# A change to a kernel

A Trainium2 kernel in raw Bass for eight cores. Each change is traced through the code before it is run; then its result is given, and at the end why.

## The inputs

From the reference program:

~~~python
D_MODEL = 1024
BATCH = 16
SEQ = 2048
DEPTH = 2
N_META = 16
HEAD_DIM = 64
N_Q_HEADS = D_MODEL // HEAD_DIM
N_KV_HEADS = N_Q_HEADS // 4
GQA_GROUP = N_Q_HEADS // N_KV_HEADS
WINDOW = 128
BLOCK = 128
POOL_WINDOWS = (2, 4, 8, 16)
N_POOL_GROUPS = len(POOL_WINDOWS)
POOL_GROUP_DIM = D_MODEL // N_POOL_GROUPS
D_FF = ((8 * D_MODEL // 3 + 255) // 256) * 256
N_MIXERS = 2
N_ATTN_LAYERS = (DEPTH + 1) // N_MIXERS
N_POOL_LAYERS = DEPTH // N_MIXERS
QKV_DIM = (N_Q_HEADS + 2 * N_KV_HEADS) * HEAD_DIM
RMS_EPS = 1e-6
NEG_INF = -1e30
kernel_name = 'hybrid_window_gqa_multiscale_pool_macaron'
def setup_inputs(seed: int = 0) -> dict:
    key = jax.random.key(seed)
    ks = jax.random.split(key, 16)
    nrm = jax.random.normal
    f32 = jnp.float32
    return {
        'x': nrm(ks[0], (BATCH, SEQ, D_MODEL), f32),
        'meta_tokens': nrm(ks[1], (N_META, D_MODEL), f32),
        'ffn_norm': 1.0 + 0.02 * nrm(ks[2], (DEPTH, 2, D_MODEL), f32),
        'w_gate_up': nrm(ks[3], (DEPTH, 2, D_MODEL, 2 * D_FF), f32) * D_MODEL ** -0.5,
        'w_down': nrm(ks[4], (DEPTH, 2, D_FF, D_MODEL), f32) * D_FF ** -0.5,
        'mixer_norm': 1.0 + 0.02 * nrm(ks[5], (DEPTH, D_MODEL), f32),
        'w_qkv': nrm(ks[6], (N_ATTN_LAYERS, D_MODEL, QKV_DIM), f32) * D_MODEL ** -0.5,
        'q_norm': 1.0 + 0.02 * nrm(ks[7], (N_ATTN_LAYERS, HEAD_DIM), f32),
        'k_norm': 1.0 + 0.02 * nrm(ks[8], (N_ATTN_LAYERS, HEAD_DIM), f32),
        'sink_logit': nrm(ks[9], (N_ATTN_LAYERS, N_Q_HEADS), f32),
        'w_o': nrm(ks[10], (N_ATTN_LAYERS, N_Q_HEADS * HEAD_DIM, D_MODEL), f32) * (N_Q_HEADS * HEAD_DIM) ** -0.5,
        'w_pool_in': nrm(ks[11], (N_POOL_LAYERS, D_MODEL, D_MODEL), f32) * D_MODEL ** -0.5,
        'w_pool_group': nrm(ks[12], (N_POOL_LAYERS, N_POOL_GROUPS, POOL_GROUP_DIM, POOL_GROUP_DIM), f32) * POOL_GROUP_DIM ** -0.5,
        'pool_scale': 1.0 + 0.02 * nrm(ks[13], (N_POOL_LAYERS, D_MODEL), f32),
        'w_pool_out': nrm(ks[14], (N_POOL_LAYERS, D_MODEL, D_MODEL), f32) * D_MODEL ** -0.5,
    }
~~~

## The kernel

This version passes the check below. Parts that the changes do not touch are left out, as marked.

~~~python
import numpy as np
from contextlib import ExitStack
import concourse.bass as bass
import concourse.mybir as mybir
from concourse.bass_utils import run_bass_kernel_spmd
F32 = mybir.dt.float32
BF16 = mybir.dt.bfloat16
AF = mybir.ActivationFunctionType
ALU = mybir.AluOpType
AX = mybir.AxisListType
D = 1024
SEQ = 2048
NM = 16
L = SEQ + NM
KC = 8
NJ = 22
EPS = 1e-6
MASKED = -1.0e7
SLOPES = [2.0 ** (-8.0 * (h + 1) / 16.0) for h in range(16)]
class Buf:
    __slots__ = ("name", "w", "prev", "r", "lo", "hi", "ov", "grp", "excl")
    def __init__(self, name, lo=None, hi=None, grp=None, excl=False):
        self.name = name
        self.excl = excl
        self.w = []
        self.prev = set()
        self.r = []
        self.grp = grp
        self.lo = lo
        self.hi = hi
        self.ov = []
# ... lines 32 to 44 left out
        self.end = None
        self.done = False
PRIO = {"C": 0, "Q": 5, "MW": 1, "MQ": 1, "MT": 4, "ML": 1, "MS": 2, "M": 3, "N": 4, "NL": 5, "R": 6, "S": 7, "W": 8, "WS": 10, "F": 9}
SEMLAT = 0.15
DMARATE = 240e3
DMALAT = 4.0
MWRATE = 45e3
LEAD = {("dve", "F"): 0.3, ("act", "F"): 0.3}
class Rec:
    def __init__(self):
        self.ops = []
        self.tag = ""
        self.bufs = []
        self.semkeys = []
    def buf(self, name, lo=None, size=None, grp=None, excl=False):
        b = Buf(name, lo, None if lo is None else lo + size, grp, excl)
        if lo is not None:
            for o in self.bufs:
                if o.lo < b.hi and b.lo < o.hi and (grp is None or o.grp != grp):
                    o.ov.append(b)
                    b.ov.append(o)
            self.bufs.append(b)
        return b
    def _add(self, eng, thr, fn, dur, reads, writes, sem, inc, nbytes, also):
        idx = len(self.ops)
        deps = set()
# ... lines 71 to 97 left out
        return op
    def op(self, eng, thr, fn, dur, reads=(), writes=(), also=False):
        return self._add(eng, thr, fn, dur, reads, writes, eng, 1, 0, also)
    def dma(self, eng, thr, semkey, items, nbytes, reads=(), writes=(), also=False):
        if semkey not in self.semkeys:
            self.semkeys.append(semkey)
        dur = (0.6 if eng == "pool" else 0.06) * len(items)
        return self._add(eng, thr, items, dur, reads, writes, semkey, 16 * len(items), nbytes, also)
    def place(self):
# ... lines 107 to 111 left out
        free = {e: 0.0 for e in ("pe", "act", "dve", "pool", "sp")}
# ... lines 113 to 171 left out
        return order
    def emit(self, order, block, semobj, last):
        ops = self.ops
        def run(e, h):
            known = {}
            for o in order[e]:
                need = {}
                for d in o.deps:
                    p = ops[d]
                    if p.eng == e and e == "pe" and p.sem == "pe":
                        continue
                    if need.get(p.sem, 0) < p.val:
                        need[p.sem] = p.val
                for s, v in need.items():
                    if known.get(s, 0) < v:
                        known[s] = v
                        h.wait_ge(semobj[s], v)
                if o.nbytes:
                    for dst, src in o.fn:
                        h.dma_start(out=dst, in_=src).then_inc(semobj[o.sem], 16)
                else:
                    o.fn(h).then_inc(semobj[o.sem], 1)
        @block.sync
        def _(h):
            run("sp", h)
            for s, v in last.items():
                h.wait_ge(semobj[s], v)
        @block.tensor
        def _(h):
            run("pe", h)
        @block.scalar
        def _(h):
            run("act", h)
        @block.vector
        def _(h):
            run("dve", h)
        @block.gpsimd
        def _(h):
            run("pool", h)
def t_pe(*ns):
    return sum(n / 2400.0 + 0.003 for n in ns)
def t_dve(n):
    return 0.16 + n / 960.0
def t_act(n):
    return 0.2 + n / 1200.0
KS = 4
JS = [(0, 4), (4, 8), (8, 12), (12, 17), (17, 22)]
# ... lines 219 to 221 left out
def subtiles(tiles):
    t0 = tiles[0][0]
    if t0 == 0:
        return [(0, 144), (144, 256), (400, 256), (656, 256), (912, 128)]
    return [(t0 + i, 256) for i in range(0, 1024, 256)]
def blocks_of(t0, t1):
    return [(b, a, n) for b, a, n in [(0, 0, 16)] + [(i + 1, 16 + 128 * i, 128) for i in range(16)] if t0 <= a < t1]
def build_program(ffns=4):
    nc = bass.Bass("TRN2", target_bir_lowering=False, dynamic_dma_scratch_size=8192)
    def din(name, shape):
        return nc.dram_tensor(name, list(shape), F32, kind="ExternalInput").ap()
# ... lines 233 to 248 left out
    outT = nc.dram_tensor("outT", [2, 128, KC, SEQ], F32, kind="ExternalOutput").ap()
    hd = [[nc.dram_tensor("h%d_%d" % (k, s), [128, KC, L], F32, kind="Internal").ap() for s in range(2)] for k in range(5)]
    qd = [nc.dram_tensor("q_%d" % s, [17, 128, D], BF16, kind="Internal").ap() for s in range(2)]
    wgu_c = nc.dram_tensor("wgu_c", [4, 128, NJ, 2048], BF16, kind="Internal").ap()
    wd_c = nc.dram_tensor("wd_c", [4, 128, KC, NJ * 128], BF16, kind="Internal").ap()
    mix_c = {k: nc.dram_tensor("c_" + k, [128, KC, n], BF16, kind="Internal").ap() for k, n in (("wq", D), ("wkv", 512), ("wo", D), ("wi", D), ("wp", D))}
    R = Rec()
    with ExitStack() as st:
        ent = st.enter_context
        TOT = 220928
        sb = ent(nc.sbuf_tensor("sb", [128, TOT // 4], F32))
        ps = ent(nc.psum_tensor("ps", [128, 8, 512], F32))
        def carve(off, nbytes, dt=F32):
            a = sb[:, off // 4:(off + nbytes) // 4]
            return a.bitcast(BF16) if dt == BF16 else a
        class Area:
            def __init__(self, base):
                self.at = base
            def take(self, nbytes, dt=F32):
                off = self.at
                self.at += (nbytes + 31) // 32 * 32
                assert self.at <= TOT, (self.at, TOT)
                return off, carve(off, nbytes, dt)
        ar = Area(0)
        _, CST = ar.take(832)
        _, IDF = ar.take(512)
        _, IDB = ar.take(256, BF16)
        _, ONE = ar.take(256, BF16)
# ... lines 277 to 284 left out
        invc = CST[:, 140:204].rearrange("p (g e) -> p g e", e=16)
        Bc = R.buf("cst")
        BPS = [R.buf("ps%d" % i, excl=True) for i in range(8)]
        XNo, XN = ar.take(KC * 1040 * 2, BF16)
        ACo, AC = ar.take(NJ * 1040 * 2, BF16)
        NW = 5
        Wt = [ar.take(5632, BF16) for _ in range(NW)]
        NR = 3
        Rt = [ar.take(4160) for _ in range(NR)]
        HN = (ar.take(8192)[1], R.buf("hn"))
        NT = 2
        Tt = [ar.take(2048) for _ in range(NT)]
        SQo, SQ = ar.take(4160, BF16)
        FA = (ar.take(4160)[1], R.buf("fa"))
        FS = [(ar.take(2080, BF16)[1], R.buf("fs")) for _ in range(2)]
        MC, RC, BRC = {}, {}, {}
        for k in range(5):
            for s_ in range(2):
                x = ar.take(136)[1]
                MC[(k, s_)], RC[(k, s_)] = x[:, 0:17], x[:, 17:34]
                BRC[(k, s_)] = [R.buf("rc") for _ in range(17)]
        RA = [(ar.take(32)[1], R.buf("ra")) for _ in range(2)]
        RB = [(ar.take(32)[1], R.buf("rb")) for _ in range(2)]
        BW = [R.buf("w%d" % i) for i in range(NW)]
        BR = [R.buf("r%d" % i) for i in range(NR)]
        Rt.append((SQo, carve(SQo, 4160)))
        BR.append(R.buf("r3", SQo, 4160))
        BT = [R.buf("t%d" % i) for i in range(NT)]
        BSQ = R.buf("sq", SQo, 4160)
        XNB = {}
        ACB = {}
        MIX = ar.at
        rot = {}
        def nxt(key, n):
            v = rot.get(key, 0)
            rot[key] = (v + 1) % n
            return v
        HB = {}
        def h_new(stage, s, t0, t1):
            e = (t0, t1, [R.buf("h") for _ in range(KC)])
            HB.setdefault((stage, s), []).append(e)
            return e[2]
        def h_bufs(stage, s, t0, t1, m=None):
            if stage < 0:
                return []
            out = []
            got = 0
            for a, b, bufs in HB[(stage, s)]:
                if a < t1 and t0 < b:
                    got += min(b, t1) - max(a, t0)
                    out += bufs if m is None else [bufs[m]]
            assert got == t1 - t0, (stage, s, t0, t1, got)
            return out
        def h_ap(stage, s, t0, t1):
            return xT[s, :, :, t0:t1] if stage < 0 else hd[stage][s][:, :, t0:t1]
        H1 = [(carve(MIX + 12288 * i, 8192), R.buf("h1_%d" % i, MIX + 12288 * i, 8192)) for i in range(5)]
        S1 = [(carve(MIX + 12288 * i + 8192, 4096, BF16), R.buf("s1_%d" % i, MIX + 12288 * i + 8192, 4096)) for i in range(5)]
        H1[0] = HN
        for i in range(5):
# ... lines 344 to 351 left out
        def stats(key, t0, t1, acc, bacc, bk, thr):
            bl = blocks_of(t0, t1)
            mc, rc, brc = MC[key], RC[key], [BRC[key][b] for b, _, _ in bl]
            def mm(h):
                for i, (b, a, n) in enumerate(bl):
                    ins = h.matmul(ps[:n, bk, 500 + i:501 + i], lhsT=acc[:, a - t0:a - t0 + n], rhs=ONE[:, 0:1], start=True, stop=True)
                return ins
            R.op("pe", thr, mm, 0.07 * len(bl) + 0.1, reads=[bacc, Bc], writes=[BPS[bk]])
            for i0, i1 in ([(0, 1)] if bl[0][2] == 16 else []) + [(sum(x[2] == 16 for x in bl), len(bl))]:
                if i0 < i1:
# ... lines 362 to 365 left out
                    R.op("pool", thr, lambda h, i0=i0, i1=i1, n=n, b=b: h.tensor_tensor(
                        out=rc[:n, b:b + i1 - i0], in0=mc[:n, b:b + i1 - i0], in1=nhalf[:n, :].to_broadcast([n, i1 - i0]), op=ALU.pow),
                        0.6 + 0.17 * (i1 - i0), reads=brc[i0:i1] + [Bc], writes=brc[i0:i1])
        def square_add(m, src, bsrc, n, acc, ring, name, thr):
            a_, ba = acc
            if m == 0:
                R.op("act", thr, lambda h: h.activation(out=a_[:, :n], in_=src, func=AF.Square), t_act(n), reads=[bsrc], writes=[ba])
                return None
            q_, bq = ring[nxt(name, 2)]
            R.op("act", thr, lambda h: h.activation(out=q_[:, :n], in_=src, func=AF.Square), t_act(n), reads=[bsrc], writes=[bq])
            o_, bo = (a_, ba) if m < KC - 1 else (q_, bq)
            R.op("pool", thr, lambda h: h.tensor_tensor(out=o_[:, :n], in0=a_[:, :n], in1=q_[:, :n], op=ALU.add), 0.25 + 0.00145 * n, reads=[ba, bq], writes=[bo])
            return q_, bq
# ... lines 379 to 388 left out
            def mt(h):
                for b, n, lo, hi, at in todo:
                    v = rc[:n, b:b + 1].to_broadcast([n, 128])
                    if hi - lo == n:
                        ins = h.transpose(ps[:, bk, at:at + n], v, IDF[:n, :n])
                    else:
                        ins = h.matmul(ps[:, bk, at:at + hi - lo], lhsT=v, rhs=IDF[:n, lo:hi], start=True, stop=True)
                return ins
            R.op("pe", thr, mt, 0.22 * len(todo), reads=[BRC[key][x[0]] for x in todo] + [Bc], writes=[BPS[bk]])
        def rms_rows(Sv, n, bk, thr, bsq, kc=1):
# ... lines 399 to 403 left out
            rb, brb = RB[i]
            def mm(h):
                for j, (a, w) in enumerate(blk):
                    for k in range(kc):
                        ins = h.matmul(ps[:w, bk, 508 + j:509 + j], lhsT=Sv[:, k, a:a + w], rhs=ONE[:, 0:1], start=(k == 0), stop=(k == kc - 1))
                return ins
# ... lines 410 to 414 left out
            def mt(h):
                for j, (a, w) in enumerate(blk):
                    ins = h.transpose(ps[:, bk, a:a + w], rb[:w, j:j + 1].to_broadcast([w, 128]), IDF[:w, :w])
                return ins
# ... lines 419 to 421 left out
        BWC = {}
        def load_w(key, w, n, src, copy, leave, reads=()):
            W_ = Wt[w][1][:, 0:n]
            if key in BWC:
                R.dma("pool", "W", "w%d" % w, [(W_, copy)], 128 * n * 2, reads=[BWC[key]], writes=[BW[w]])
                return
            R.dma("pool", "W", "w%d" % w, [(W_, src)], 128 * n * 4, reads=reads, writes=[BW[w]])
            if not leave:
                return
            BWC[key] = R.buf("wc")
            R.dma("sp", "WS", "wc%d" % w, [(copy, W_)], 128 * n * 2, reads=[BW[w]], writes=[BWC[key]])
        def ffn_unit(s, f, tiles, src, dst):
# ... lines 434 to 437 left out
            XV = XN[:, 0:KC * nt].rearrange("p (k t) -> p k t", k=KC)
            AV = AC[:, 0:NJ * nt].rearrange("p (j t) -> p j t", j=NJ)
# ... lines 440 to 464 left out
            def xbufs(a, n):
                return [bx[i] for i, (c, m) in enumerate(subs) if c < a + n and a < c + m]
            for j in range(NJ):
# ... lines 468 to 470 left out
                for ti, (a, n) in enumerate(tiles):
                    pg = nxt("gu", 2)
                    for g in range(2):
                        for k0 in range(0, KC, KS):
                            def mm(h, g=g, pg=pg, a=a, n=n, Wv=Wv, k0=k0):
                                for k in range(k0, k0 + KS):
                                    ins = h.matmul(ps[:, 2 * pg + g, :n], lhsT=Wv[:, g, k, :], rhs=XV[:, k, a - t0:a - t0 + n], start=(k == 0), stop=(k == KC - 1))
                                return ins
                            R.op("pe", "F", mm, t_pe(*[n] * KS), reads=[BW[w]] + xbufs(a, n), writes=[BPS[2 * pg + g]])
                    t = nxt("t", NT)
                    T = Tt[t][1]
# ... lines 482 to 490 left out
            for m in range(KC):
                w = nxt("w", NW)
                Wv = Wt[w][1][:, 0:2816].rearrange("p (j c) -> p j c", j=NJ)
                load_w((f, 1, m), w, 2816, wd[f, :, m, :], wd_c[f, :, m, :], f > 0)
                r = nxt("r", NR if src < 0 else NR + 1)
                Rv = Rt[r][1][:, 0:nt]
                R.dma("sp", "R", "rl%d" % r, [(Rv, h_ap(src, s, t0, t0 + nt)[:, m, :])], 128 * nt * 4, reads=h_bufs(src, s, t0, t0 + nt, m), writes=[BR[r]])
                for ti, (a, n) in enumerate(tiles):
                    bk = nxt("dn", 3)
                    for j0, j1 in JS:
                        def mm(h, j0=j0, j1=j1, bk=bk, a=a, n=n, Wv=Wv):
                            for j in range(j0, j1):
                                ins = h.matmul(ps[:, bk, :n], lhsT=Wv[:, j, :], rhs=AV[:, j, a - t0:a - t0 + n], start=(j == 0), stop=(j == NJ - 1))
                            return ins
                        R.op("pe", "F", mm, t_pe(*[n] * (j1 - j0)), reads=[BW[w]] + [ACB[kx][j][ti] for j in range(j0, j1)], writes=[BPS[bk]])
                    R.op("dve", "F", lambda h, bk=bk, a=a, n=n, Rv=Rv: h.scalar_tensor_tensor(
                        out=Rv[:, a - t0:a - t0 + n], in0=ps[:, bk, :n], scalar=0.25, in1=Rv[:, a - t0:a - t0 + n], op0=ALU.mult, op1=ALU.add),
                        t_dve(n), reads=[BPS[bk], BR[r]], writes=[BR[r]], also=ti > 0)
                if dst < 5:
                    acc = square_add(m, Rv, BR[r], nt, FA, FS, "fs", "Q")
# ... lines 511 to 515 left out
            if dst < 5:
                late.append(lambda: stats((dst, s), t0, t0 + nt, *acc, 3, "Q"))
        am = Area(MIX)
        def mtake(area, name, nbytes, dt=F32):
            off, a = area.take(nbytes, dt)
            return a, R.buf(name, off, nbytes)
        def pieces(key, W_, src, np_, b, reads=()):
            n = KC // np_
            kc = key[1:]
            size = 128 * KC * W_.shape[2] * 2
            if kc in BWC:
                R.dma("pool", "MW", key, [(W_, mix_c[kc])], size, reads=[BWC[kc]], writes=[b])
                return
            for i in range(np_):
                R.dma("pool", "MW", key, [(W_[:, n * i:n * i + n, :], src[:, n * i:n * i + n, :])], size * 2 // np_, reads=reads, writes=[b], also=i > 0)
            if kc in mix_c:
                keep(kc, W_, b)
        def keep(kc, W_, b):
            BWC[kc] = R.buf("wc")
            R.dma("sp", "WS", "c" + kc, [(mix_c[kc], W_)], 128 * KC * W_.shape[2] * 2, reads=[b], writes=[BWC[kc]])
        Ko, Kt = am.take(2 * L * 2, BF16)
        Kt = Kt.rearrange("p (r t) -> p r t", r=2)
        Vo, Vt = am.take(16 * 512, BF16)
        Vt = Vt.rearrange("p (b r x d) -> p b r x d", b=16, r=2, x=2)
        Km, BKm = mtake(am, "Km", 256, BF16)
        Km = Km.rearrange("p (h c) -> p h c", h=4)
        Vm, BVm = mtake(am, "Vm", 128, BF16)
        QKV0 = am.at
        BK = [R.buf("K%d" % b, Ko, 4 * L, "K") for b in range(17)]
        aq = Area(QKV0)
        V0, BV0 = mtake(aq, "v0", 512, BF16)
        BV = [BV0] + [R.buf("V%d" % b, Vo, 16 * 512, "V") for b in range(16)]
        WQ, BWQ = mtake(aq, "wq", 16384, BF16)
        WQ = WQ.rearrange("p (k c) -> p k c", k=KC)
        WKV, BWKV = mtake(aq, "wkv", 8192, BF16)
        WKV = WKV.rearrange("p (k c) -> p k c", k=KC)
        HQ = [mtake(aq, "hq%d" % i, KC * 128 * 4) for i in range(2)]
        RAW = [mtake(aq, "raw%d" % i, 6144) for i in range(2)]
        XQ = [mtake(aq, "xq%d" % i, 2048, BF16) for i in range(2)]
        SF, BSF = mtake(aq, "sf", 2560, BF16)
        QN = [mtake(aq, "qn%d" % i, 2048, BF16) for i in range(2)]
        KN = [mtake(aq, "kn%d" % i, 1024) for i in range(2)]
        QS = [mtake(aq, "qs%d" % i, 2048, BF16) for i in range(2)]
        CX = [mtake(aq, "cx%d" % i, 128) for i in range(2)]
        CY = [mtake(aq, "cy%d" % i, 128) for i in range(2)]
        at = Area(QKV0)
        WO, BWO = mtake(at, "wo", 16384, BF16)
        WO = WO.rearrange("p (k c) -> p k c", k=KC)
        NABS, Btab = mtake(at, "nabs", 1536)
        NABS = NABS.rearrange("p (r a) -> p r a", r=3)
        BM0, Bbm0 = mtake(at, "bm0", 512)
        BMM, Bbmm = mtake(at, "bmm", 64)
        NB0, Bnb0 = mtake(at, "nb0", 64)
        QT = [mtake(at, "qt%d" % i, 2048, BF16) for i in range(2)]
        TM = [mtake(at, "tm%d" % i, 6144) for i in range(2)]
        TMM, BTMM = mtake(at, "tmm", 2048)
        PT = [mtake(at, "pt%d" % i, 3072, BF16) for i in range(4)]
        PM = [mtake(at, "pm%d" % i, 1024, BF16) for i in range(2)]
        RD = [mtake(at, "rd%d" % i, 2048) for i in range(2)]
        OD = [mtake(at, "od%d" % i, 2048) for i in range(2)]
        OT, BOT = mtake(at, "ot", 8 * 272 * 2, BF16)
        RS = [mtake(at, "res%d" % i, 1088) for i in range(6)]
        OA = mtake(at, "oa", 1088)
        OS = [mtake(at, "os%d" % i, 544, BF16) for i in range(2)]
        BQD = [[R.buf("qd") for _ in range(17)] for _ in range(2)]
        def attention(s, first):
            src, dst = 0, 1
            R.tag = "qkv%d" % s
            gate = [Bgate] if first else []
            pieces("mwkv", WKV, wkv_d, 2, BWKV, gate)
            pieces("mwq", WQ, wq_d, 4, BWQ, gate)
            if first:
                R.op("dve", "M", lambda h: h.memset(Km, 0.0), 0.3, writes=[BKm])
                R.op("dve", "M", lambda h: h.memset(Vm, 0.0), 0.3, writes=[BVm])
            blocks = [(0, 16)] + [(16 + 128 * i, 128) for i in range(16)]
            def qkv(b):
                ks, nk = blocks[b]
                i = b % 2
                hq, bhq = HQ[i]
                Hb = hq[:, 0:KC * nk].rearrange("p (k t) -> p k t", k=KC)
                R.dma("sp", "ML", "hq%d" % i, [(Hb, h_ap(src, s, ks, ks + nk))], 128 * KC * nk * 4, reads=h_bufs(src, s, ks, ks + nk), writes=[bhq])
                yield
                raw, braw = RAW[i]
                xq_, bxq = XQ[i]
                xv = xq_[:, 0:KC * nk].rearrange("p (k t) -> p k t", k=KC)
                R.op("dve", "M", lambda h: h.tensor_tensor(out=xv, in0=Hb, in1=gains[:, 4, :].rearrange("p (k o) -> p k o", o=1).to_broadcast([128, KC, nk]), op=ALU.mult),
                     t_dve(8 * nk), reads=[bhq, Bc], writes=[bxq])
                yield
                cx, bcx = CX[i]
                cy, bcy = CY[i]
                R.op("dve", "M", lambda h: h.tensor_scalar(out=cx[:nk, 20:21], in0=MC[(src, s)][:nk, b:b + 1], scalar1=64.0 * EPS, scalar2=None, op0=ALU.mult),
                     0.2, reads=[BRC[(src, s)][b]], writes=[bcx])
                for bk, W_, bw, c0, r0 in ((6, WKV, BWKV, 0, 1024), (4, WQ, BWQ, 0, 0), (5, WQ, BWQ, 512, 512)):
                    def mm(h, bk=bk, W_=W_, c0=c0):
                        for k in range(KC):
                            ins = h.matmul(ps[:nk, bk, :], lhsT=xv[:, k, :], rhs=W_[:, k, c0:c0 + 512], start=(k == 0), stop=(k == KC - 1))
                        return ins
                    R.op("pe", "M", mm, t_pe(*[512] * 8), reads=[bxq, bw], writes=[BPS[bk]])
                    R.op("act", "M", lambda h, bk=bk, r0=r0: h.activation(out=raw[:nk, r0:r0 + 512], in_=ps[:nk, bk, :], func=AF.Copy),
                         t_act(512), reads=[BPS[bk]], writes=[braw], also=bk < 6)
                yield
                R.op("act", "M", lambda h: h.activation(out=SF[:nk, :], in_=raw[:nk, 0:1280], func=AF.Square), t_act(1280), reads=[braw], writes=[BSF])
                R.op("dve", "M", lambda h: h.tensor_reduce(out=cx[:nk, 0:20], in_=SF[:nk, :].rearrange("p (h d) -> p h d", d=64), axis=AX.X, op=ALU.add),
                     t_dve(1280), reads=[BSF, bcx], writes=[bcx])
                R.op("dve", "M", lambda h: h.tensor_scalar(out=cx[:nk, 0:20], in0=cx[:nk, 0:20], scalar1=cx[:nk, 20:21], scalar2=None, op0=ALU.add),
                     0.2, reads=[bcx], writes=[bcx])
                R.op("pool", "M", lambda h: h.tensor_tensor(out=cy[:nk, 0:20], in0=cx[:nk, 0:20], in1=nhalf[:nk, :].to_broadcast([nk, 20]), op=ALU.pow),
                     4.4, reads=[bcx, Bc], writes=[bcy])
                yield
                R.op("dve", "M", lambda h: h.tensor_tensor(out=cy[:nk, 0:20], in0=cy[:nk, 0:20], in1=cvec[:nk, :], op=ALU.mult),
                     0.2, reads=[bcy, Bc], writes=[bcy])
                kn, bkn = KN[i]
                qn, bqn = QN[i]
                R.op("dve", "M", lambda h: h.tensor_tensor(out=kn[:nk, :].rearrange("p (h d) -> p h d", d=64), in0=raw[:nk, 1024:1280].rearrange("p (h d) -> p h d", d=64),
                                                           in1=cy[:nk, 16:20].rearrange("p (h o) -> p h o", o=1).to_broadcast([nk, 4, 64]), op=ALU.mult),
                     t_dve(256), reads=[braw, bcy], writes=[bkn])
                R.op("act", "M", lambda h: h.activation(out=Vt[:nk, b - 1, :, :, :].rearrange("p r x d -> p (r x d)") if b else V0[:nk, :], in_=raw[:nk, 1280:1536], func=AF.Identity, scale=RC[(src, s)][:nk, b:b + 1]),
                     t_act(256) + 0.1, reads=[braw, BRC[(src, s)][b]], writes=[BV[b]])
                R.op("dve", "M", lambda h: h.tensor_tensor(out=qn[:nk, :].rearrange("p (h d) -> p h d", d=64), in0=raw[:nk, 0:1024].rearrange("p (h d) -> p h d", d=64),
                                                           in1=cy[:nk, 0:16].rearrange("p (h o) -> p h o", o=1).to_broadcast([nk, 16, 64]), op=ALU.mult),
                     t_dve(1024), reads=[braw, bcy], writes=[bqn])
                qs, bqs = QS[i]
                qv = qs[:, 0:8 * nk]
                def mk(h):
                    for r in range(2):
                        ins = h.transpose(ps[:, 6, 128 * r:128 * r + nk], kn[:nk, 128 * r:128 * r + 128], IDF[:nk, :nk])
                    return ins
                R.op("pe", "M", mk, 0.6, reads=[bkn, Bc], writes=[BPS[6]])
                tb = ps[:, 7, :].bitcast(BF16)
                def mq(h):
                    for c in range(8):
                        ins = h.transpose(tb[:, 128 * c:128 * c + nk], qn[:nk, 128 * c:128 * c + 128], IDB[:nk, :nk])
                    return ins
                R.op("pe", "M", mq, 0.7, reads=[bqn, Bc], writes=[BPS[7]])
                R.op("dve", "M", lambda h: h.tensor_scalar(out=Kt[:, :, ks:ks + nk], in0=ps[:, 6, 0:256].rearrange("p (r t) -> p r t", r=2)[:, :, 0:nk],
                                                           scalar1=gq, scalar2=gk, op0=ALU.mult, op1=ALU.mult),
                     t_dve(2 * nk), reads=[BPS[6], Bc], writes=[BK[b]])
                R.op("act", "M", lambda h: h.activation(out=qv.rearrange("p (c t) -> p c t", c=8), in_=tb.rearrange("p (c t) -> p c t", c=8)[:, :, 0:nk], func=AF.Copy),
                     t_act(8 * nk), reads=[BPS[7]], writes=[bqs])
                R.dma("sp", "MS", "qs%d" % i, [(qd[s][b, :, 0:8 * nk], qv)], 128 * 16 * nk, reads=[bqs], writes=[BQD[s][b]])
                if b == 0:
                    for r in range(2):
                        for x in range(2):
                            lo = 64 * x
                            R.op("dve", "M", lambda h, r=r, x=x, lo=lo: h.tensor_copy(out=Km[lo:lo + 64, 2 * r + x, 0:16], in_=Kt[lo:lo + 64, r, 0:16]),
                                 0.2, reads=[BK[0], BKm], writes=[BKm])
                    for kv in range(4):
                        R.op("act", "M", lambda h, kv=kv: h.activation(out=Vm[32 * kv:32 * kv + 16, :], in_=V0[0:16, 64 * kv:64 * kv + 64], func=AF.Copy),
                             0.3, reads=[BV[0], BVm], writes=[BVm])
            run = [qkv(b) for b in range(0 if first else 1, 17)]
            nb = len(run)
            for i in (0, 1):
                next(run[i])
            next(run[0])
            for i in range(nb + 1):
                if i + 2 < nb:
                    next(run[i + 2])
                if i + 1 < nb:
                    next(run[i + 1])
                if i < nb:
                    next(run[i])
                if i >= 1:
                    next(run[i - 1], None)
# ... lines 679 to 684 left out
            def scores(qb, p, prev):
                b = qb + 1
                ks, nq = blocks[b]
                W = 4 * nq
                qi = b % 2
# ... lines 690 to 698 left out
                if p == 0:
                    bk = 4 + nxt("s", 2)
                    def mmm(h):
                        for kv in range(4):
                            ins = h.matmul(ps[32 * kv:32 * kv + 32, bk, :W], lhsT=Km[:, kv, :], rhs=qv[:, (kv // 2) * W:(kv // 2) * W + W],
                                           start=True, stop=True, tile_position=(0, 32 * kv))
                        return ins
                    R.op("pe", "M", mmm, t_pe(W) + 0.3, reads=[BKm, bqt], writes=[BPS[bk]])
                    bm = (BMM if qb < 0 else BM0).rearrange("p (o a) -> p o a", o=1).to_broadcast([128, 4, nq])
                    R.op("dve", "M", lambda h: h.tensor_tensor(out=TMM[:, :W].rearrange("p (g a) -> p g a", g=4), in0=ps[:, bk, :W].rearrange("p (g a) -> p g a", g=4), in1=bm, op=ALU.add),
# ... lines 709 to 711 left out
                    for g in range(4):
                        R.op("act", "M", lambda h, g=g: h.activation(out=pm[:, g * nq:(g + 1) * nq], in_=TMM[:, g * nq:(g + 1) * nq], func=AF.Exp,
                                                                     scale=slopeP[:, g:g + 1], bias=cbP[:, g, max(qb, 0):max(qb, 0) + 1]),
                             t_act(nq) + 0.2, reads=[BTMM, Bc], writes=[bpm], also=g > 0)
                    rot["pmcur"] = pi
                out["pm"] = rot["pmcur"]
                out["pt"] = []
                tms = [nxt("tm", 2) for _ in range(2)]
                for r, (kb, tab, btab) in enumerate(kbs):
                    kks, nk = blocks[kb]
                    bks = [4 + nxt("s", 2) for _ in range(2)]
                    def mm(h, bks=bks, kks=kks, nk=nk):
                        for x in range(2):
                            ins = h.matmul(ps[:nk, bks[x], :W], lhsT=Kt[64 * x:64 * x + 64, p, kks:kks + nk], rhs=qv[64 * x:64 * x + 64, p * W:p * W + W], start=True, stop=True)
                        return ins
                    R.op("pe", "M", mm, t_pe(W) + 0.3, reads=[BK[kb], bqt], writes=[BPS[bks[0]], BPS[bks[1]]])
                    if prev is not None:
                        pv(prev, 1)
                    for x in range(2):
                        tm, btm = TM[tms[x]]
                        R.op("dve", "M", lambda h, x=x, r=r, bks=bks, tm=tm, tab=tab: h.tensor_tensor(
                            out=tm[:, r * 512:r * 512 + W].rearrange("p (g a) -> p g a", g=4), in0=ps[:, bks[x], :W].rearrange("p (g a) -> p g a", g=4),
                            in1=tab.to_broadcast([128, 4, nq]), op=ALU.add),
                            t_dve(W), reads=[BPS[bks[x]], btab], writes=[btm], also=r > 0)
                nr = len(kbs)
                for x in range(2):
                    tm, btm = TM[tms[x]]
                    pi = nxt("pt", 4)
                    pt, bpt = PT[pi]
                    out["pt"].append(pi)
                    kv = 2 * p + x
                    for g in range(4):
                        R.op("act", "M", lambda h, g=g, kv=kv, tm=tm, pt=pt: h.activation(
                            out=pt.rearrange("p (r w) -> p r w", r=3)[:, 0:nr, g * nq:(g + 1) * nq], in_=tm.rearrange("p (r w) -> p r w", r=3)[:, 0:nr, g * nq:(g + 1) * nq],
                            func=AF.Exp, scale=SLOPES[4 * kv + g]),
                            t_act(nr * nq), reads=[btm], writes=[bpt], also=g > 0)
                return out
            def pv(o, count=99):
                b, nq, p = o["b"], o["nq"], o["p"]
                W = 4 * nq
                pm, bpm = PM[o["pm"]]
                for r in range(o["next"], min(o["next"] + count, 1 + len(o["kbs"]))):
                    last = r == len(o["kbs"])
                    kb = None if r == 0 else o["kbs"][r - 1]
                    def mm(h, r=r, kb=kb, last=last):
                        for bk in (6, 7):
                            for x in range(2):
                                kv = 2 * p + x
                                if r == 0:
                                    w = (Vm if bk == 6 else ONE[:, 0:64])[32 * kv:32 * kv + 32, :]
                                    ins = h.matmul(ps[64 * x:64 * x + 64, bk, :W], lhsT=w, rhs=pm[32 * kv:32 * kv + 32, :W], start=True, stop=False,
                                                   tile_position=(32 * kv, 64 * x))
                                else:
                                    nk = blocks[kb][1]
                                    w = Vt[:nk, kb - 1, p, x, :] if bk == 6 else ONE[:nk, 0:64]
                                    pt = PT[o["pt"][x]][0]
                                    ins = h.matmul(ps[64 * x:64 * x + 64, bk, :W], lhsT=w, rhs=pt[:nk, (r - 1) * 512:(r - 1) * 512 + W], start=False, stop=last,
                                                   tile_position=(0, 64 * x))
                        return ins
                    R.op("pe", "M", mm, t_pe(W, W) + 0.2, reads=[BVm, bpm, Bc] if r == 0 else [BV[kb], Bc] + [PT[i][1] for i in o["pt"]], writes=[BPS[6], BPS[7]])
                    o["next"] = r + 1
            def pv_out(o):
                W = 4 * o["nq"]
                ri = nxt("rd", 2)
                rd, brd = RD[ri]
                od, bod = OD[ri]
                R.op("act", "M", lambda h: h.activation(out=rd[:, :W], in_=ps[:, 7, :W], func=AF.Copy), t_act(W), reads=[BPS[7]], writes=[brd])
                R.op("act", "M", lambda h: h.activation(out=od[:, :W], in_=ps[:, 6, :W], func=AF.Copy), t_act(W), reads=[BPS[6]], writes=[bod])
                for c in range(2):
                    w2 = W // 2
                    R.op("dve", "M", lambda h, c=c, w2=w2: h.reciprocal(out=rd[:, c * w2:c * w2 + w2], in_=rd[:, c * w2:c * w2 + w2]), 0.16 + 0.006 * w2,
                         reads=[brd], writes=[brd], also=True)
                return ri
            def fin(o, ri):
                b, nq, p = o["b"], o["nq"], o["p"]
                W = 4 * nq
                rd, brd = RD[ri]
                g0 = 0 if b < 3 else (b - 1) // 2 * 256 + 16
                ng = 272 if b < 3 else 256
                ov = OT[:, 0:8 * ng].rearrange("p (c t) -> p c t", c=8)
                a0 = blocks[b][0] - g0
                od, bod = OD[ri]
                first_o = p == 0 and (b == 0 or b > 1 and b % 2 == 1)
                R.op("dve", "M", lambda h: h.tensor_tensor(
                    out=ov[:, 4 * p:4 * p + 4, a0:a0 + nq], in0=od[:, :W].rearrange("p (g a) -> p g a", g=4), in1=rd[:, :W].rearrange("p (g a) -> p g a", g=4), op=ALU.mult),
                    t_dve(W), reads=[bod, brd], writes=[BOT], also=not first_o)
                if p == 1 and b > 0 and b % 2 == 0:
                    oproj(g0, ng, ov)
            def oproj(g0, ng, ov):
                hb = h_new(dst, s, g0, g0 + ng)
                for m in range(KC):
                    ri = nxt("res", 6)
                    rv, brv = RS[ri]
                    R.dma("sp", "ML", "res%d" % ri, [(rv[:, 0:ng], h_ap(src, s, g0, g0 + ng)[:, m, :])], 128 * ng * 4, reads=h_bufs(src, s, g0, g0 + ng, m), writes=[brv])
                    bk = 4 + nxt("s", 2)
                    def mm(h, m=m, bk=bk):
                        for c in range(8):
                            ins = h.matmul(ps[:, bk, :ng], lhsT=WO[:, c, 128 * m:128 * m + 128], rhs=ov[:, c, :], start=(c == 0), stop=(c == 7))
                        return ins
                    R.op("pe", "M", mm, t_pe(*[ng] * 8), reads=[BWO, BOT], writes=[BPS[bk]])
                    R.op("dve", "M", lambda h, bk=bk, rv=rv: h.tensor_tensor(out=rv[:, 0:ng], in0=ps[:, bk, :ng], in1=rv[:, 0:ng], op=ALU.add),
                         t_dve(ng), reads=[BPS[bk], brv], writes=[brv])
                    acc = square_add(m, rv[:, 0:ng], brv, ng, OA, OS, "os", "MT")
                    R.dma("sp", "MS", "ress%d" % ri, [(hd[dst][s][:, m, g0:g0 + ng], rv[:, 0:ng])], 128 * ng * 4, reads=[brv], writes=[hb[m]])
                stats((dst, s), g0, g0 + ng, *acc, 4 + nxt("s", 2), "MT")
            work = [(qb, p) for qb in range(-1, 16) for p in range(2)]
            prev = None
# ... lines 819 to 833 left out
        WI, BWI = mtake(ap_, "wi", 16384, BF16)
        WI = WI.rearrange("p (k c) -> p k c", k=KC)
        WP, BWP = mtake(ap_, "wp", 16384, BF16)
        WP = WP.rearrange("p (k c) -> p k c", k=KC)
        tmpo = ap_.at
        HP, BHP = mtake(ap_, "hp", KC * 430 * 4)
        XP, BXP = mtake(ap_, "xp", KC * 430 * 2, BF16)
        PLo, PL = ap_.take(KC * 414 * 2, BF16)
        BPL = [R.buf("pl%d" % i, PLo, KC * 414 * 2, "PL") for i in range(KC)]
        UU = [mtake(ap_, "u%d" % i, 1792) for i in range(2)]
        TT = [mtake(ap_, "tt%d" % i, 1792) for i in range(2)]
        PR = [mtake(ap_, "pr%d" % i, 1664) for i in range(6)]
        PA = mtake(ap_, "pa", 1600)
        PQ = [mtake(ap_, "pq%d" % i, 800, BF16) for i in range(2)]
        PS_, BPSM = mtake(ap_, "psm", 128)
        aw = Area(tmpo)
        WT, BWT = mtake(aw, "wt", 16384, BF16)
        WT = WT.rearrange("p (k c) -> p k c", k=KC)
        WG, BWG = mtake(aw, "wg", 4096, BF16)
        WG = WG.rearrange("p (k c) -> p k c", k=KC)
        SC, BSC = mtake(aw, "sc", 4096)
        def poolmix(s):
# ... lines 856 to 859 left out
            else:
# ... lines 861 to 863 left out
                for m in range(KC):
                    for gg in range(2):
                        bk = 4 + nxt("p", 4)
                        def mm(h, m=m, gg=gg, bk=bk):
                            for g2 in range(2):
                                g = 2 * gg + g2
                                for kk in range(2):
                                    ins = h.matmul(ps[:, bk, 256 * g2:256 * g2 + 256], lhsT=WT[:, 2 * g + kk, 128 * m:128 * m + 128], rhs=WG[:, 2 * g + kk, :],
                                                   start=(kk == 0), stop=(kk == 1))
                            return ins
# ... lines 874 to 879 left out
            for o0, o1 in outs:
# ... lines 881 to 893 left out
                for ch in range(KC):
# ... lines 895 to 898 left out
                    bk = 4 + nxt("p", 4)
                    def mm(h, ch=ch, bk=bk, n=n, Xv=Xv):
                        for k in range(KC):
                            ins = h.matmul(ps[:, bk, :n], lhsT=WI[:, k, 128 * ch:128 * ch + 128], rhs=Xv[:, k, :], start=(k == 0), stop=(k == KC - 1))
                        return ins
# ... lines 904 to 939 left out
                for m in range(KC):
# ... lines 941 to 943 left out
                    bk = 4 + nxt("p", 4)
                    def mm(h, m=m, bk=bk, no=no, Pv=Pv):
                        for c in range(8):
                            ins = h.matmul(ps[:, bk, :no], lhsT=WP[:, c, 128 * m:128 * m + 128], rhs=Pv[:, c, :], start=(c == 0), stop=(c == 7))
                        return ins
# ... lines 949 to 954 left out
        def ffn(s, f):
            src = (-1, 1, 2, 4)[f]
            dst = (0, 2, 3, 5)[f]
            for tiles in ((U0L if f == 3 or (s, f) == (1, 0) else U0), U1):
                ffn_unit(s, f, tiles, src, dst)
# ... lines 960 to 975 left out
        sems = {k: ent(nc.semaphore("s_" + k)) for k in ["pe", "act", "dve", "pool", "sp"]}
        for k in R.semkeys:
            sems[k] = ent(nc.semaphore("d_" + k))
        block = ent(nc.Block())
        order = R.place()
        last = {}
# ... lines 982 to 987 left out
_CACHE = {}
def _fm(v):
    return np.ascontiguousarray(v.reshape(KC, 128).T)
def _wfm(w):
    return np.ascontiguousarray(w.reshape(KC, 128, -1).transpose(1, 0, 2))
# ... lines 993 to 1015 left out
def kernel(x, meta_tokens, ffn_norm, w_gate_up, w_down, mixer_norm, w_qkv, q_norm, k_norm,
# ... lines 1017 to 1033 left out
    for kv in range(4):
# ... lines 1035 to 1045 left out
    cst[:, 136] = np.tile(np.asarray(q_norm[0], f), 2)
    cst[:, 137] = np.tile(np.asarray(k_norm[0], f), 2)
# ... lines 1048 to 1078 left out
~~~

## The check

Each version is built for the chip and then run in the instruction-level simulator with its race detector on. The run must end, and the outputs must be finite and agree with the reference within bounds. A version can fail by a data race, a semaphore race, a deadlock, NaN or inf, wrong values, a read of memory that it has not written, or a refusal by the build. The simulator fills memory that was never written with NaN and refuses most reads of bytes that still belong to an earlier tile. The race detector takes semaphore waits and drains, with what follows from them, as order. Queue order serves between TensorE's matmuls and transposes, except in the row-tile case below; on another engine it does not order a compute instruction's write after an earlier compute instruction's read, whatever the distance. It also counts as data races, when nothing orders them, two engines on one PSUM bank and 32-partition quadrant, reads included; two matmuls from different row tiles of one tiling mode into one bank and quadrant; and two Pool instructions in which different Q7 cores both read or both write the same 16 partitions, the cores being counted from each operand's start partition. A wait on an engine's compute instruction covers its earlier compute instructions. Most reads of SBUF or PSUM bytes last written under another tensor's name are refused, padding included.

## Change 1, to the kernel above

~~~diff
--- before.py
+++ after.py
@@ -298,9 +298,10 @@
         FA = (ar.take(4160)[1], R.buf("fa"))
         FS = [(ar.take(2080, BF16)[1], R.buf("fs")) for _ in range(2)]
         MC, RC, BRC = {}, {}, {}
+        MR = ar.take(1360)[1]
         for k in range(5):
             for s_ in range(2):
-                x = ar.take(136)[1]
+                x = MR[:, 68 * k + 34 * s_:68 * k + 34 * s_ + 34]
                 MC[(k, s_)], RC[(k, s_)] = x[:, 0:17], x[:, 17:34]
                 BRC[(k, s_)] = [R.buf("rc") for _ in range(17)]
         RA = [(ar.take(32)[1], R.buf("ra")) for _ in range(2)]
@@ -537,9 +538,14 @@
         Kt = Kt.rearrange("p (r t) -> p r t", r=2)
         Vo, Vt = am.take(16 * 512, BF16)
         Vt = Vt.rearrange("p (b r x d) -> p b r x d", b=16, r=2, x=2)
+        V1o, V1 = am.take(128, BF16)
+        def v_one(kb, kv, n):
+            v = Vo + 512 * (kb - 1) + 128 * kv
+            return carve(v, 2 * (V1o - v), BF16).rearrange("p (a d) -> p a d", a=2)[:n, :, 0:64]
         Km, BKm = mtake(am, "Km", 256, BF16)
         Km = Km.rearrange("p (h c) -> p h c", h=4)
-        Vm, BVm = mtake(am, "Vm", 128, BF16)
+        Vm, BVm = mtake(am, "Vm", 256, BF16)
+        BV1 = R.buf("V1", V1o, 128)
         QKV0 = am.at
         BK = [R.buf("K%d" % b, Ko, 4 * L, "K") for b in range(17)]
         aq = Area(QKV0)
@@ -586,7 +592,9 @@
             pieces("mwq", WQ, wq_d, 4, BWQ, gate)
             if first:
                 R.op("dve", "M", lambda h: h.memset(Km, 0.0), 0.3, writes=[BKm])
-                R.op("dve", "M", lambda h: h.memset(Vm, 0.0), 0.3, writes=[BVm])
+                R.op("dve", "M", lambda h: h.memset(Vm[:, 0:64], 0.0), 0.3, writes=[BVm])
+                R.op("dve", "M", lambda h: h.memset(Vm[:, 64:128], 1.0), 0.3, writes=[BVm], also=True)
+                R.op("dve", "M", lambda h: h.memset(V1, 1.0), 0.3, writes=[BV1])
             blocks = [(0, 16)] + [(16 + 128 * i, 128) for i in range(16)]
             def qkv(b):
                 ks, nk = blocks[b]
@@ -660,7 +668,7 @@
                             R.op("dve", "M", lambda h, r=r, x=x, lo=lo: h.tensor_copy(out=Km[lo:lo + 64, 2 * r + x, 0:16], in_=Kt[lo:lo + 64, r, 0:16]),
                                  0.2, reads=[BK[0], BKm], writes=[BKm])
                     for kv in range(4):
-                        R.op("act", "M", lambda h, kv=kv: h.activation(out=Vm[32 * kv:32 * kv + 16, :], in_=V0[0:16, 64 * kv:64 * kv + 64], func=AF.Copy),
+                        R.op("act", "M", lambda h, kv=kv: h.activation(out=Vm[32 * kv:32 * kv + 16, 0:64], in_=V0[0:16, 64 * kv:64 * kv + 64], func=AF.Copy),
                              0.3, reads=[BV[0], BVm], writes=[BVm])
             run = [qkv(b) for b in range(0 if first else 1, 17)]
             nb = len(run)
@@ -754,29 +762,27 @@
                     last = r == len(o["kbs"])
                     kb = None if r == 0 else o["kbs"][r - 1]
                     def mm(h, r=r, kb=kb, last=last):
-                        for bk in (6, 7):
-                            for x in range(2):
-                                kv = 2 * p + x
-                                if r == 0:
-                                    w = (Vm if bk == 6 else ONE[:, 0:64])[32 * kv:32 * kv + 32, :]
-                                    ins = h.matmul(ps[64 * x:64 * x + 64, bk, :W], lhsT=w, rhs=pm[32 * kv:32 * kv + 32, :W], start=True, stop=False,
-                                                   tile_position=(32 * kv, 64 * x))
-                                else:
-                                    nk = blocks[kb][1]
-                                    w = Vt[:nk, kb - 1, p, x, :] if bk == 6 else ONE[:nk, 0:64]
-                                    pt = PT[o["pt"][x]][0]
-                                    ins = h.matmul(ps[64 * x:64 * x + 64, bk, :W], lhsT=w, rhs=pt[:nk, (r - 1) * 512:(r - 1) * 512 + W], start=False, stop=last,
-                                                   tile_position=(0, 64 * x))
+                        for x in range(2):
+                            kv = 2 * p + x
+                            if r == 0:
+                                ins = h.matmul(ps[:, 6 + x, :W], lhsT=Vm[32 * kv:32 * kv + 32, :], rhs=pm[32 * kv:32 * kv + 32, :W], start=True, stop=False,
+                                               tile_position=(32 * kv, 0))
+                            else:
+                                nk = blocks[kb][1]
+                                pt = PT[o["pt"][x]][0]
+                                ins = h.matmul(ps[:, 6 + x, :W], lhsT=v_one(kb, kv, nk), rhs=pt[:nk, (r - 1) * 512:(r - 1) * 512 + W], start=False, stop=last)
                         return ins
-                    R.op("pe", "M", mm, t_pe(W, W) + 0.2, reads=[BVm, bpm, Bc] if r == 0 else [BV[kb], Bc] + [PT[i][1] for i in o["pt"]], writes=[BPS[6], BPS[7]])
+                    R.op("pe", "M", mm, t_pe(W) + 0.1 if r == 0 else t_pe(W, W), reads=[BVm, bpm] if r == 0 else [BV[kb], BV1] + [PT[i][1] for i in o["pt"]], writes=[BPS[6], BPS[7]])
                     o["next"] = r + 1
             def pv_out(o):
                 W = 4 * o["nq"]
                 ri = nxt("rd", 2)
                 rd, brd = RD[ri]
                 od, bod = OD[ri]
-                R.op("act", "M", lambda h: h.activation(out=rd[:, :W], in_=ps[:, 7, :W], func=AF.Copy), t_act(W), reads=[BPS[7]], writes=[brd])
-                R.op("act", "M", lambda h: h.activation(out=od[:, :W], in_=ps[:, 6, :W], func=AF.Copy), t_act(W), reads=[BPS[6]], writes=[bod])
+                for dst_, bd, lo in ((rd, brd, 64), (od, bod, 0)):
+                    for x in range(2):
+                        R.op("act", "M", lambda h, x=x, dst_=dst_, lo=lo: h.activation(out=dst_[64 * x:64 * x + 64, :W], in_=ps[lo:lo + 64, 6 + x, :W], func=AF.Copy),
+                             t_act(W), reads=[BPS[6 + x]], writes=[bd], also=x > 0)
                 for c in range(2):
                     w2 = W // 2
                     R.op("dve", "M", lambda h, c=c, w2=w2: h.reciprocal(out=rd[:, c * w2:c * w2 + w2], in_=rd[:, c * w2:c * w2 + w2]), 0.16 + 0.006 * w2,
~~~

### Trace

1. The hunks in order.
 - Hunk 1: the ten `ar.take(136)` become one `MR = ar.take(1360)`, sliced by 34 floats.
 - Hunk 2: a 128-byte `V1` follows `Vt`; `v_one` builds a two-piece stationary operand; `Vm` grows from 128 to 256 bytes; `BV1` is new; `QKV0` moves.
 - Hunk 3: memsets of `Vm[:, 0:64]` to 0, `Vm[:, 64:128]` to 1 and `V1` to 1.
 - Hunk 4: the ACT copy into `Vm` is limited to columns 0:64.
 - Hunk 5: `pv` gives each head x its own bank 6+x, with values in partitions 0-63 and denominators in 64-127; `pv_out` does four half-partition ACT copies.

2. Hunk 1. The last slice starts at 68*4+34 = 306 and ends at 340 floats, which is 1360 bytes. No two slices meet. `MC`, `RC` and their buffers keep their meaning. The old cost was 10*160 = 1600 bytes and the new one is 1376, so `MIX` drops by 224.

3. Does the space hold? Printed takes up to `MIX`: 832+512+256+256 = 1856; XN 16640 gives 18496; AC 45760 gives 64256; W 28160 gives 92416; R 12480 gives 104896; HN 8192 gives 113088; T 4096 gives 117184; SQ, FA and FS at 4160 each give 129664; MR 1376 gives 131040; RA and RB 128 give 131168. Then `am`: 8256+8192+128+256+256 = 17088, so `QKV0` = 148256.
 `at`: WO 16384, NABS 1536, BM0 512, BMM and NB0 128, QT 4096, TM 12288, TMM 2048, PT 12288, PM 2048, RD 4096, OD 4096, OT 4352, RS 6528, OA 1088, OS 1088, in all 72576. The end is 220832 against 220928, 96 to spare; before it was 220800. Lines 277 to 284 could hold a take; the old pass limits it to 128 bytes, and only a take of exactly 128 would break the new sum. `aq` takes 62976 and ends at 211232.

4. `v_one` addresses. `V1o` = Vo+8192, since 8192 is a multiple of 32.
 - kb=1, kv=0: v = Vo, the carve is 16384 bytes, each half 8192; piece 0 is Vo..Vo+128 and piece 1 starts at V1o.
 - kb=8, kv=2: v = Vo+3840, half = 4352, so piece 1 starts at Vo+8192 again.
 - kb=16, kv=3: v = Vo+8064, half = 128 bytes = 64 elements, piece 1 at V1o.
 The longest carve ends 8192 past V1o, far inside `sb`. The step is at most 4096 elements, under the 16-bit step limit the Trainium skill gives for an operand, and it stays in the partition.

5. Are those the right values? qkv writes `Vt[:nk, b - 1, :, :, :]` flattened as r, x, d, so head 2r+x sits at 128*(2r+x) bytes of a 512-byte block. `kv = 2 * p + x` picks it. kb=0 would have indexed `Vt` at -1 in the old line; meta keys come through `Vm`, so kb starts at 1. Block 0 alone has 16 rows, so nk is 128.

6. Who writes `V1` before the first read? `memset(V1, 1.0)` on DVE covers 64 bf16 on all partitions, with `writes=[BV1]`; the matmul lists `BV1` in its reads, so it waits for the DVE semaphore. It is written only when `first`. Does it survive until sample 1? `V1` is at MIX+16448..16576, where the old `Km` began, and `Km` and `Vm` must survive on the same terms. The grown tail 16832..17088 lies inside H1[1] as printed (12288..20480) and WP's size if `ap_` starts at MIX, exactly as the old `Km` did; the sample order itself is in left-out lines. Within attention, V0 and WO start at `QKV0`, past `Vm`.

7. `Vm`. Both memsets run on DVE, the second with `also=True` as a disjoint part; the ACT copies carry `reads=[BV[0], BVm]`, so both precede them. The copies fill rows 32kv..32kv+15 of columns 0:64; rows 16-31 stay 0 and the ones half is never overwritten. The ones half equals the removed `ONE[:, 0:64]` rows, so masked rows contribute as before. No byte read by r=0 is unwritten.

8. r=0 matmuls. Operand `[32, 128]` at rows 32kv, out 128 partitions, `tile_position=(32 * kv, 0)`. p=0: row 0 to bank 6, row 32 to bank 7. p=1: row 64 to bank 6, row 96 to bank 7. Row start matches `pm[32 * kv:...]`; column start 0 matches the output. Can row tiles collide in one bank? Inside one op the banks differ. Between p=0 and p=1, bank 6 takes row tiles 0 and 64, but pass p=1 writes `BPS[6]` and `BPS[7]` after ACT has read them, and ACT waited for p=0: a semaphore chain through `reads=[BPS[6 + x]]`. r=1 uses the full array, another tiling mode, so queue order serves.

9. Accumulation. r=0 has `start=True` over all four quadrants of its bank, and every later r adds with `start=False` on the same 128 partitions and W columns. One group per bank is open, which is simpler than the old two halves. W is at most 512, one bank.

10. Is the stationary operand `[n, 2, 64]` legal? Its partitions come from dim 0 and the later dims are element steps, which the operand rule in the Trainium skill admits. It counts 128 columns against 128 output partitions. Whether the builder's matmul demands a two-dimensional `lhsT` is not printed; no other printed `lhsT` has this form, so some doubt stays here.

11. `pv_out`. For rd, lo=64: bank 6 rows 64-127 go to rd[0:64], bank 7 rows 64-127 to rd[64:128]. For od, lo=0: bank 6 rows 0-63 to od[0:64], bank 7 rows 0-63 to od[64:128]. That restores the layout the old banks gave. Starts are 0 and 64 with 64 partitions; ACT already moves across partitions in the `Vm` copy. Does a reader miss a half? The reciprocals have `reads=[brd]` and `fin` has `reads=[bod, brd]`; the second copy uses `also`, the idiom used for `braw` and `btm`. `_add` is partly left out, but those buffers rely on the same joining of writers.

12. Bank conflicts. Each pv op writes both BPS[6] and BPS[7], so the next r=0 must wait for all four ACT reads. The scores use banks 4 and 5. The dropped `Bc` in the reads matches the dropped `ONE` operand. New durations only alter the order `place` chooses; every wait still comes from the listed buffers, and no new cycle appears in them.

13. Weighing: no certain fault was found. The riskiest new access is the two-piece `lhsT` from `v_one`; the equality of both halves at V1o - v bytes closes its address and `BV1` its order. Remaining doubts are a builder check on that shape and the 96-byte margin. The version is expected to pass, with a build refusal the likeliest alternative.

Verdict before the run: it passes the check (chance of passing: 82 in 100).

### Result

The version was refused by the build.

~~~text
AssertionError: matmul: the stationary operand (lhsT) lowers to [[110464, 128], [4096, 2], [1, 64]], which must be a [K, M] pattern with exactly one free dimension (got 3 dims including the partition dim); slice or rearrange lhsT so its free dims merge (the compiler back end: "RHS AP can only have one free dimension")
  line 199, in emit: @block.tensor
  line 201, in _: run("pe", h)
  line 193, in run: o.fn(h).then_inc(semobj[o.sem], 1)
  line 773, in mm: ins = h.matmul(ps[:, 6 + x, :W], lhsT=v_one(kb, kv, nk), rhs=pt[:nk, (r - 1) * 512:(r - 1) * 512 + W], start=False, stop=last)
~~~

## Why change 1 failed

Another version passed the same check. Against the failing version:

~~~diff
--- before.py
+++ after.py
@@ -536,21 +536,16 @@
             R.dma("sp", "WS", "c" + kc, [(mix_c[kc], W_)], 128 * KC * W_.shape[2] * 2, reads=[b], writes=[BWC[kc]])
         Ko, Kt = am.take(2 * L * 2, BF16)
         Kt = Kt.rearrange("p (r t) -> p r t", r=2)
-        Vo, Vt = am.take(16 * 512, BF16)
-        Vt = Vt.rearrange("p (b r x d) -> p b r x d", b=16, r=2, x=2)
-        V1o, V1 = am.take(128, BF16)
-        def v_one(kb, kv, n):
-            v = Vo + 512 * (kb - 1) + 128 * kv
-            return carve(v, 2 * (V1o - v), BF16).rearrange("p (a d) -> p a d", a=2)[:n, :, 0:64]
+        Vo, Vf = am.take(16 * 768, BF16)
+        Vt = Vf.rearrange("p (b r x d) -> p b r x d", b=16, r=2, x=3)
         Km, BKm = mtake(am, "Km", 256, BF16)
         Km = Km.rearrange("p (h c) -> p h c", h=4)
         Vm, BVm = mtake(am, "Vm", 256, BF16)
-        BV1 = R.buf("V1", V1o, 128)
         QKV0 = am.at
         BK = [R.buf("K%d" % b, Ko, 4 * L, "K") for b in range(17)]
         aq = Area(QKV0)
         V0, BV0 = mtake(aq, "v0", 512, BF16)
-        BV = [BV0] + [R.buf("V%d" % b, Vo, 16 * 512, "V") for b in range(16)]
+        BV = [BV0] + [R.buf("V%d" % b, Vo, 16 * 768, "V") for b in range(16)]
         WQ, BWQ = mtake(aq, "wq", 16384, BF16)
         WQ = WQ.rearrange("p (k c) -> p k c", k=KC)
         WKV, BWKV = mtake(aq, "wkv", 8192, BF16)
@@ -577,8 +572,8 @@
         TMM, BTMM = mtake(at, "tmm", 2048)
         PT = [mtake(at, "pt%d" % i, 3072, BF16) for i in range(4)]
         PM = [mtake(at, "pm%d" % i, 1024, BF16) for i in range(2)]
-        RD = [mtake(at, "rd%d" % i, 2048) for i in range(2)]
-        OD = [mtake(at, "od%d" % i, 2048) for i in range(2)]
+        RD = [mtake(at, "rd", 2048)]
+        OD = [mtake(at, "od", 2048)]
         OT, BOT = mtake(at, "ot", 8 * 272 * 2, BF16)
         RS = [mtake(at, "res%d" % i, 1088) for i in range(6)]
         OA = mtake(at, "oa", 1088)
@@ -592,9 +587,10 @@
             pieces("mwq", WQ, wq_d, 4, BWQ, gate)
             if first:
                 R.op("dve", "M", lambda h: h.memset(Km, 0.0), 0.3, writes=[BKm])
-                R.op("dve", "M", lambda h: h.memset(Vm[:, 0:64], 0.0), 0.3, writes=[BVm])
-                R.op("dve", "M", lambda h: h.memset(Vm[:, 64:128], 1.0), 0.3, writes=[BVm], also=True)
-                R.op("dve", "M", lambda h: h.memset(V1, 1.0), 0.3, writes=[BV1])
+                for kv in range(4):
+                    for half in range(2):
+                        R.op("dve", "M", lambda h, kv=kv, half=half: h.memset(Vm[32 * kv:32 * kv + 32, 64 * half:64 * half + 64], float(half != kv % 2)), 0.1, writes=[BVm], also=kv + half > 0)
+                R.op("dve", "M", lambda h: h.memset(Vf.rearrange("p (e d) -> p e d", d=192)[:, :, 64:128], 1.0), 2.5, writes=BV[1:])
             blocks = [(0, 16)] + [(16 + 128 * i, 128) for i in range(16)]
             def qkv(b):
                 ks, nk = blocks[b]
@@ -637,8 +633,9 @@
                 R.op("dve", "M", lambda h: h.tensor_tensor(out=kn[:nk, :].rearrange("p (h d) -> p h d", d=64), in0=raw[:nk, 1024:1280].rearrange("p (h d) -> p h d", d=64),
                                                            in1=cy[:nk, 16:20].rearrange("p (h o) -> p h o", o=1).to_broadcast([nk, 4, 64]), op=ALU.mult),
                      t_dve(256), reads=[braw, bcy], writes=[bkn])
-                R.op("act", "M", lambda h: h.activation(out=Vt[:nk, b - 1, :, :, :].rearrange("p r x d -> p (r x d)") if b else V0[:nk, :], in_=raw[:nk, 1280:1536], func=AF.Identity, scale=RC[(src, s)][:nk, b:b + 1]),
-                     t_act(256) + 0.1, reads=[braw, BRC[(src, s)][b]], writes=[BV[b]])
+                R.op("act", "M", lambda h: h.activation(out=Vt[:nk, b - 1, :, 0:3:2, :] if b else V0[:nk, :].rearrange("p (r x d) -> p r x d", r=2, x=2),
+                                                        in_=raw[:nk, 1280:1536].rearrange("p (r x d) -> p r x d", r=2, x=2), func=AF.Identity, scale=RC[(src, s)][:nk, b:b + 1]),
+                     t_act(256) + 0.1, reads=[braw, BRC[(src, s)][b]], writes=[BV[b]], also=b > 0)
                 R.op("dve", "M", lambda h: h.tensor_tensor(out=qn[:nk, :].rearrange("p (h d) -> p h d", d=64), in0=raw[:nk, 0:1024].rearrange("p (h d) -> p h d", d=64),
                                                            in1=cy[:nk, 0:16].rearrange("p (h o) -> p h o", o=1).to_broadcast([nk, 16, 64]), op=ALU.mult),
                      t_dve(1024), reads=[braw, bcy], writes=[bqn])
@@ -668,7 +665,7 @@
                             R.op("dve", "M", lambda h, r=r, x=x, lo=lo: h.tensor_copy(out=Km[lo:lo + 64, 2 * r + x, 0:16], in_=Kt[lo:lo + 64, r, 0:16]),
                                  0.2, reads=[BK[0], BKm], writes=[BKm])
                     for kv in range(4):
-                        R.op("act", "M", lambda h, kv=kv: h.activation(out=Vm[32 * kv:32 * kv + 16, 0:64], in_=V0[0:16, 64 * kv:64 * kv + 64], func=AF.Copy),
+                        R.op("act", "M", lambda h, kv=kv: h.activation(out=Vm[32 * kv:32 * kv + 16, 64 * (kv % 2):64 * (kv % 2) + 64], in_=V0[0:16, 64 * kv:64 * kv + 64], func=AF.Copy),
                              0.3, reads=[BV[0], BVm], writes=[BVm])
             run = [qkv(b) for b in range(0 if first else 1, 17)]
             nb = len(run)
@@ -770,18 +767,20 @@
                             else:
                                 nk = blocks[kb][1]
                                 pt = PT[o["pt"][x]][0]
-                                ins = h.matmul(ps[:, 6 + x, :W], lhsT=v_one(kb, kv, nk), rhs=pt[:nk, (r - 1) * 512:(r - 1) * 512 + W], start=False, stop=last)
+                                v = 192 * (2 * (kb - 1) + p) + 64 * x
+                                ins = h.matmul(ps[:, 6 + x, :W], lhsT=Vf[:nk, v:v + 128], rhs=pt[:nk, (r - 1) * 512:(r - 1) * 512 + W], start=False, stop=last)
                         return ins
-                    R.op("pe", "M", mm, t_pe(W) + 0.1 if r == 0 else t_pe(W, W), reads=[BVm, bpm] if r == 0 else [BV[kb], BV1] + [PT[i][1] for i in o["pt"]], writes=[BPS[6], BPS[7]])
+                    R.op("pe", "M", mm, t_pe(W) + 0.1 if r == 0 else t_pe(W, W), reads=[BVm, bpm] if r == 0 else [BV[kb]] + [PT[i][1] for i in o["pt"]], writes=[BPS[6], BPS[7]])
                     o["next"] = r + 1
             def pv_out(o):
                 W = 4 * o["nq"]
-                ri = nxt("rd", 2)
+                ri = 0
                 rd, brd = RD[ri]
                 od, bod = OD[ri]
-                for dst_, bd, lo in ((rd, brd, 64), (od, bod, 0)):
+                for dst_, bd, sw in ((rd, brd, 1), (od, bod, 0)):
                     for x in range(2):
-                        R.op("act", "M", lambda h, x=x, dst_=dst_, lo=lo: h.activation(out=dst_[64 * x:64 * x + 64, :W], in_=ps[lo:lo + 64, 6 + x, :W], func=AF.Copy),
+                        lo, li = 64 * x, 64 * (x ^ sw)
+                        R.op("act", "M", lambda h, x=x, dst_=dst_, lo=lo, li=li: h.activation(out=dst_[lo:lo + 64, :W], in_=ps[li:li + 64, 6 + x, :W], func=AF.Copy),
                              t_act(W), reads=[BPS[6 + x]], writes=[bd], also=x > 0)
                 for c in range(2):
                     w2 = W // 2
~~~

In `pv`, each matmul with r ≥ 1 takes `lhsT=v_one(kb, kv, nk)`. That helper joins a value block to the distant `V1` with `rearrange("p (a d) -> p a d", a=2)[:n, :, 0:64]`. For kb=1, kv=0 the gap `V1o - v` is 8192 bytes, or 4096 bf16 elements, so the operand lowers to `[4096, 2], [1, 64]`. The 110464 is the row of `sb` in bf16, 220928/2. Two pieces 4096 apart cannot merge, and the builder stops while `emit` runs the PE stream. The rule, one free dimension for a stationary operand, comes from the message. Only kb=16, kv=3, with a step of 64, would have merged.

The repair cures it. Each head pair becomes 192 contiguous elements, value, ones, value (`x=3`), with the ones set by the strided memset of `Vf`. `lhsT=Vf[:nk, v:v + 128]` then has one free dimension. Odd heads now see ones first, hence the swapped halves in `Vm` and `li = 64 * (x ^ sw)`. `Vt` and `V1` took 8192+128 bytes and `Vf` takes 12288, 3968 more; single `RD` and `OD` give back 4096.

The earlier passing kernel used `Vt[:nk, kb - 1, p, x, :]`, one free dimension.

On a chip. The build refuses this version, so no program exists and nothing reaches a chip.

The trace in hindsight. Step 10 went wrong. It asked the deciding question and then answered that "the later dims are element steps, which the operand rule in the Trainium skill admits". That rule tells how partitions and later dims are addressed in general. The step also noted that "no other printed `lhsT` has this form". That was the evidence: every other one (`Wv[:, g, k, :]`, `WT[:, 2 * g + kk, 128 * m:128 * m + 128]`, even the broadcast `v`) keeps a single free dim. Step 4 had already worked out the gaps that keep the pieces from merging for all but the last head of the last block.

Step 13 then ranked this certain refusal as leftover doubt, and its "no certain fault was found" fell with it. The byte sums of steps 3 and 4 recount correctly; the refusal came in `emit`, after every `take` assert.

To carry over. When a change builds a matmul's `lhsT` from separated pieces, write out its lowered [step, count] list and check that the free dims merge into one, since outside `perf_mode=DoubleRow` the builder refuses a stationary operand with two.
